# A change to a kernel

A Trainium2 kernel in raw Bass. Each change is traced through the code before it is run; then its result is given, and at the end why.

## The inputs

From the reference program:

~~~python
D_MODEL = 1024
BATCH = 1
SEQ = 512
DEPTH = 2
A_HEADS = 4
A_HEAD_DIM = 64
A_WIDTH = A_HEADS * 2 * A_HEAD_DIM
Q_BLOCK = 128
B_WIDTH = 512
B_GROUPS = 4
B_GROUP_DIM = B_WIDTH // B_GROUPS
B_CHUNK = 128
C_HEADS = 8
C_HEAD_DIM = 64
C_WIDTH = C_HEADS * C_HEAD_DIM
C_PATTERNS = ((128, 1), (512, 4), (2048, 16))
C_BLOCK = 128
N_BRANCH = 3
BRANCH_WIDTH = 512
IN_COLS = 4 * A_WIDTH + 3 * B_WIDTH + 4 * C_WIDTH + N_BRANCH * D_MODEL
ROPE_THETA = 500000.0
ROPE_FRAC = 4
EPS = 1e-6
HEAD_DIM = 64
GROUP_HEADS = 4
GROUP_WIDTH = GROUP_HEADS * HEAD_DIM
N_GROUPS = 4
MIX_WIDTH = N_GROUPS * GROUP_WIDTH
BLOCK = 128
NEG_INF = -1e30
FOX_H = GROUP_HEADS
FOX_BIAS_INIT = 3.0
MLA_H = GROUP_HEADS
MLA_Q_RANK = D_MODEL // 4
MLA_KV_RANK = D_MODEL // 8
MLA_NOPE = HEAD_DIM
MLA_ROPE = HEAD_DIM // 2
MLA_V = HEAD_DIM
ROPE_THETA_2 = 10000.0
SB_H = GROUP_HEADS
SWA_H = GROUP_HEADS
SWA_KV_H = 2
WINDOW = 128
D_FF = ((8 * D_MODEL + 767) // 768) * 256
ALPHA = (2.0 * DEPTH) ** 0.25
def setup_inputs(seed=0):
    out = dict(first_inputs(seed))
    for name, value in second_inputs(seed + 1).items():
        if name != "x":
            out[name + "_2"] = value
    return out
def setup_inputs(seed=0):
    import zlib
    import numpy as np
    out = dict(_drawn_inputs(seed))
    spreads = {}
    factors = {'lam_k1': 2.705,
     'lam_q2': 2.928,
     'subln_g': 3.949,
     'sgu_ln_g': 7.19,
     'sgu_ln_b': 8.0,
     'fox_b_f_2': 64.0,
     'mla_g_q_2': 8.0,
     'mla_g_kv_2': 7.242,
     'swa_sinks_2': 7.216,
     'mix_g_2': 5.257}
    for name, (base, spread) in spreads.items():
        noise = np.random.default_rng([zlib.crc32(name.encode()), seed]).standard_normal(out[name].shape)
        drawn = base * np.exp(spread * noise) if base else spread * noise
        out[name] = __import__('jax').numpy.asarray(drawn.astype(out[name].dtype))
    for name, factor in factors.items():
        out[name] = (out[name] * factor).astype(out[name].dtype)
    return out
~~~

## The kernel

This version passes the check below. Parts that the changes do not touch are left out, as marked.

~~~python
import math
from contextlib import ExitStack
import concourse.bass as bass
from concourse import mybir
F32 = mybir.dt.float32
F32R = mybir.dt.float32r
I32 = mybir.dt.int32
ALU = mybir.AluOpType
ACT = mybir.ActivationFunctionType
AX = mybir.AxisListType
DEPTH = 2
SEQ = 512
D = 1024
P = 128
NB = SEQ // P
# ... lines 16 to 23 left out
HD = 64
# ... lines 25 to 33 left out
B2_PACKED = (("wq0",), ("wk",), ("wv",), ("cq0",), ("cq1",), ("wq1",), ("ckv",), ("kr",), ("uq0", "uqr", "uk0", "uv0"), ("sq0",),
# ... lines 35 to 49 left out
C_INV = C_SEL + 4 * P
C_KEEP = C_INV + 8
M_CAUSAL, M_STRICT = 0, P
M_MULT = 2 * P
M_WIDTH = M_MULT + SEQ
P1_NORM, P1_SUBLN, P1_LAM, P1_INIT, P1_KEEP = 0, 8, 9, 9 + 4 * HD, 10 + 4 * HD
P1_COLS = 11 + 4 * HD
P2_GQ, P2_GKV, P2_MIX, P2_BF, P2_SINK = 0, 2, 3, 11, 12
P2_GIN, P2_BIN, P2_G1, P2_B1 = 16, 24, 32, 40
P2_COLS = 48
COLS = max(P1_COLS, P2_COLS)
ROWP = 2048
class Steps:
    def __init__(self, eng, sem):
        self.eng, self.sem, self.n = eng, sem, 0
    def __call__(self, ins):
        ins.then_inc(self.sem, 1)
        self.n += 1
        return self.n
    def wait(self, value=None):
        self.eng.wait_ge(self.sem, self.n if value is None else value)
TOTAL1 = {"unit_done": B1_UNITS, "tile_out0": 20 + 3 * KD, "tile_out1": 20 + 3 * KD, "tok_ready": 3 * (NB - 1), "tok_out": 2 * NB,
          "r_ready": 16, "r_out": 16, "rot_loaded0": 64 * N_ATT, "rot_loaded1": 64 * N_ATT, "qk_ready": 2 * N_ATT, "qk_placed": 96 * N_ATT,
          "scores_ready": 64, "max_ready": 64, "probs_ready": 64, "probs_normed": 32, "t_ready": 48, "t_out": 48,
          "pv_done": 32, "o_out": N_ATT, "sq_ready": N_A, "rs_ready": N_A, "z_ready": 4 + N_ATT, "v_ready": NB,
# ... lines 75 to 81 stand in the diff
          "latent_ready": 3, "gu_ready": 22}
class Counts:
    def __init__(self, names, stage):
        self.names, self.ones, self.twos = names, min(stage, DEPTH), max(stage - DEPTH, 0)
    def __call__(self, sem, value):
        name = self.names.get(sem.num, "")
        return self.ones * TOTAL1.get(name, 0) + self.twos * TOTAL2.get(name, 0) + value
def program(nc, x_in, pos_in, const_in, mask_in, swa_in, rope2_in, col_in, w_in, row1_in,
            row2_in, out):
    ctx = ExitStack()
    with ctx:
        base = nc.sbuf_base
        top = [(base + 31) // 32 * 32]
        addr = {}
        def sb(name, shape, dt=F32, at=None):
            size = 4
            for s in shape[1:]:
                size *= s
            offset = top[0] if at is None else at
            addr[name] = offset
            if at is None:
                top[0] += (size + 31) // 32 * 32
            return nc.alloc_sbuf_tensor_at(name, shape, dt, offset=offset)
        names = {}
# ... lines 106 to 143 left out
        rope_b = sb("rope_b", [P, SEQ])
# ... lines 145 to 173 left out
        k_lo = [[sb(f"k_lo{2 * i + m}", [P, SEQ], F32R, at=at) for m, at in enumerate(pair)]
                for i, pair in enumerate(((addr["ks0"], addr["ks1"]), (addr["rope_b"], addr["const"] + 4 * C_SEL)))]
        q_lo = sb("q_lo", [P, SEQ], F32R, at=addr["qs0"])
        sq_tmp = rope_b
        sq_hi = sb("sq_hi", [P, SEQ], F32R, at=addr["rope_b"])
# ... lines 179 to 205 left out
        small_done = sem("small_done")
        unit_done = sem("unit_done")
        tile_out = [sem(f"tile_out{b}") for b in range(2)]
        tok_ready = sem("tok_ready")
        tok_out = sem("tok_out")
# ... lines 211 to 223 left out
        r_ready = sem("r_ready")
        r_out = sem("r_out")
        rot_loaded = [sem(f"rot_loaded{i}") for i in range(2)]
        rot_cleared = sem("rot_cleared")
        qk_ready = sem("qk_ready")
# ... lines 229 to 256 left out
        gate_in = sem("gate_in")
        key_placed = sem("key_placed")
        rope_split = sem("rope_split")
# ... lines 260 to 277 left out
        KR_AT = B2_RING.index(("kr",))
        KR_UNITS = [first_unit(DEPTH + layer) + KR_AT for layer in range(DEPTH)]
        EXCHANGED = {B2_WO + 3: B2_WO + 4, B2_WO + 4: B2_WO + 3}
        def stored_at(n):
# ... lines 282 to 284 left out
            n += EXCHANGED.get(unit, unit) - unit
# ... lines 286 to 303 left out
        def block_of(h, half, tb):
            return h[:, 4 * half:4 * half + 4, tb * P:(tb + 1) * P]
        def by_k(bank):
            return bank[:, :].rearrange("p (k t) -> p k t", t=P)
        def normed(e, tb, half):
            return (NB + 1) * e + tb + 1 + (half if tb == NB - 1 else 0) - 1 if e else tb + 1
        def place(e, tb, half):
            return 2 * NB * e + (2 * tb + half if e else NB * half + tb) + 1
        def entry_transpose(pe, e, tb, src, halves=(0, 1)):
# ... lines 313 to 318 left out
            for half in halves:
                if half and e and tb == NB - 1:
                    pe.wait_ge(norm_in, normed(e, tb, 1))
                for k in range(4):
                    last = nc.tensor.transpose(entry_banks(e, tb)[half][:, k * P:(k + 1) * P],
                                               src[:, (4 * half + k) * P:(4 * half + k + 1) * P], ident)
                last.then_inc(xt_ready, 1)
        def entry_hi(act, e, tb, halves=(0, 1)):
            for half in halves:
                act.wait_ge(xt_ready, place(e, tb, half))
                nc.scalar.activation(block_of(h_hi, half, tb), by_k(entry_banks(e, tb)[half]), ACT.Copy).then_inc(xt_hi, 1)
        def entry_lo(dve, e, tb, halves=(0, 1)):
            for half in halves:
                dve.wait_ge(xt_hi, place(e, tb, half))
                nc.vector.tensor_tensor(block_of(h_lo, half, tb), by_k(entry_banks(e, tb)[half]),
                                        block_of(h_hi, half, tb).bitcast(F32), ALU.subtract).then_inc(xt_lo, 1)
# ... lines 335 to 365 left out
        def tile_part(pe, n, b, before, ks, kt=KD, mov=None, at=0, done=unit_done):
# ... lines 367 to 406 left out
        def tok_unit(pe, n0, j, units, kts, st_hi, st_lo, before, banks=TOK):
            split_wait(pe, n0 + j)
            for tb in range(NB):
                if j == 0 and before:
                    pe.wait_ge(tok_out, before - NB + tb + 1)
                last = tok_block(n0 + j, j, tb, kts, st_hi, st_lo, banks)
                if j == units - 1 and tb < NB - 1:
                    last.then_inc(tok_ready, 1)
# ... lines 415 to 419 left out
        def tok_group_by_block(pe, n0, units, kts, st_hi, st_lo, before, operand, after, banks=TOK):
# ... lines 421 to 425 left out
        def tok_rest_by_block(pe, n0, units, kts, st_hi, st_lo, after, banks=TOK):
            for tb in range(NB):
# ... lines 428 to 433 left out
                if tb < NB - 1:
                    last.then_inc(tok_ready, 1)
                after(tb)
        def tok_wait(dve, before, tb, n_end):
            if tb < NB - 1:
                dve.wait_ge(tok_ready, before + tb + 1)
# ... lines 440 to 485 left out
        def masked_max(bank, mask, to, low):
            return nc.vector.tensor_tensor_reduce(out=to, in0=bank, in1=mask, scale=-1.0, scalar=3.0e38,
# ... lines 488 to 492 left out
        SWA, MLA, SB, FOX = range(4)
        KIND = (SWA, SWA, MLA, MLA, SB, SB, FOX, FOX)
        SOFTMAX = {0: 0, 1: 1, 2: 2, 3: 3, 6: 4, 7: 5}
        SB0 = KIND.index(SB)
# ... lines 497 to 501 left out
        PARTS, ENDS = {}, {}
        queue = [(name, k) for name in B2_TILES[3:] for k in range(B2_KT.get(name, KD))]
        for step in range(STEPS):
            for half in range(2):
                PARTS[step, half], queue = queue[:QUOTA[step][half]], queue[QUOTA[step][half]:]
                ENDS[step, half] = [name for name, k in PARTS[step, half] if k == B2_KT.get(name, KD) - 1]
        assert not queue
        TILE = {name: t for t, name in enumerate(B2_TILES)}
        WHERE = {}
        DONE = {}
        for n, unit in enumerate(B2_RING):
            at = 0
            for name in unit:
                WHERE[name] = (n, at)
                at += B2_KT.get(name, KD)
                before = sum(signal is small_done for signal, _ in DONE.values())
                DONE[name] = (unit_done, n + 1) if name == unit[-1] else (small_done, before + 1)
        PREFIX = {SWA: "w", MLA: "u", SB: "s", FOX: "f"}
        LATE = {0: "wv", 2: "cq", 4: "ckv", 7: "uv0", 10: "uv1", 11: "e1", 14: "sv0", 18: "sv1", 19: "e3",
                22: "fv0", 27: "e5", 28: "fv1"}
        R2 = {name: i for i, name in enumerate([LATE[step] for step in sorted(LATE)] + ["e7"])}
        ROTATE2 = {5: "kr", 6: "qr"}
        GATE_STEP = 13
        rot2 = {"kr": rope_b, "qr": nrm}
        STACK = 3 * 32
# ... lines 527 to 533 stand in the diff
        assert len(R1) == TOTAL1["r_out"] and len(R2) == TOTAL2["r_out"]
        assert sum(signal is small_done for signal, _ in DONE.values()) == TOTAL2["small_done"]
        vw_t = ext[3][:, :].rearrange("p (b c) -> p b c", c=P)
        DEST = {"wq0": wq_t[0], "wq1": wq_t[1], "wk": wk_t, "ckv": ckv_t, "cq0": cq_t[0], "cq1": cq_t[1],
                "kr": raw_t[0], "uqr": raw_t[1], "uq0": qs[0], "uq1": qs[1], "uk0": ks[0], "uk1": ks[1],
                "sq0": wq_t[0], "sq1": cq_t[0], "sk0": wk_t, "sk1": ckv_t,
                "fq0": qs[0], "fq1": qs[1], "fk0": ks[0], "fk1": ks[1],
                "wv": raw_t[1], "uv0": raw_t[0], "uv1": raw_t[1], "sv0": raw_t[0], "sv1": raw_t[1],
                "fv0": raw_t[0], "fv1": raw_t[1]}
        def q_name(a):
            return f"{PREFIX[KIND[a]]}q{a % 2}"
        def k_name(a):
            return "wk" if KIND[a] == SWA else f"{PREFIX[KIND[a]]}k{a % 2}"
        def v_name(a):
            return "wv" if KIND[a] == SWA else f"{PREFIX[KIND[a]]}v{a % 2}"
        def v_of(a):
            return vw_t if KIND[a] == SWA else vs[a % 2]
        def head_of(a, m):
            i = a % 2
            return i + 2 * m if KIND[a] == SWA else 2 * i + m
        def first_key(a, qb):
            return max(0, qb - 1) * P if KIND[a] == SWA else 0
        def u_of(a, qb, m):
            return 8 * SOFTMAX[a] + 2 * qb + m
        def w_of(a, j):
            return 8 * (a - SB0) + 2 * j
        def banks(a, qb):
            if KIND[a] == SB:
                return (S, T)[qb % 2]
            return PT if a == N_ATT - 1 and qb % 2 == 0 else S
        def probs_at(a, qb):
            return sz if KIND[a] == FOX and qb % 2 else prob
# ... lines 566 to 573 left out
        assert not any(PARTS[step, half] for step in range(TAIL, STEPS) for half in range(2))
        OUT_FILL = {TAIL + 2: 0, TAIL + 3: 1}
        OUT_AT = (ext[0], ext[1], ext[0], ext[1], ext[0], ext[1], ext[3], rope_a)
        def step_before(a, qb, steps=1):
            return divmod(NB * a + qb - steps, NB) if NB * a + qb >= steps else None
        def is_sb(step):
            return step >= 0 and KIND[step // NB] == SB
        mla_scale = (HD + HD // 2) ** -0.5
        def sync_program(sp):
# ... lines 583 to 588 left out
                    gates = stored_at(n) - KR_AT + GATES_AT
                    for unit, cols in ((stored_at(n), slice(32, P)), (gates, slice(0, 32))):
                        sp.dma_start(raw[:, :, cols], w_in[unit, :, :].rearrange("p (k c) -> p k c", c=P)[:, :, cols]) \
                          .then_inc(raw_loaded[r % RAW], 16)
                    return
                sp.dma_start(raw_w[r % RAW][:, :], w_in[stored_at(n), :, :]).then_inc(raw_loaded[r % RAW], 16)
            def load_extra(e, freed):
                sp.wait_ge(unit_done, freed)
                for i in range(2):
                    n = FIRST_OF[e] + i
                    sp.dma_start(raw_of(n), w_in[stored_at(n), :, :]).then_inc(extra_loaded[i], 16)
            sp.dma_start(const[:, 0:2 * P], const_in[:, 0:2 * P]).then_inc(ident_loaded, 16)
            sp.dma_start(colp[:, :], col_in[0, :, :]).then_inc(cols_loaded, 16)
            for tb in range(NB):
                sp.dma_start(x[:, tb, :], x_in[tb * P:(tb + 1) * P, :]).then_inc(x_loaded[tb], 16)
                if tb < 2:
                    load(tb)
            load(2)
            load(3)
            sp.dma_start(cos[:, :].bitcast(I32), pos_in.partition_broadcast(P)).then_inc(pos_loaded, 16)
            sp.dma_start(const[:, C_INV:C_KEEP], const_in[:, C_INV:C_KEEP]).then_inc(inv_loaded, 16)
            sp.dma_start(const[:, 2 * P:C_SEL], const_in[:, 2 * P:C_SEL]).then_inc(params_loaded, 16)
            sp.dma_start(rowp[:, :], row1_in[0, :, :]).then_inc(rows_loaded, 16)
            sp.dma_start(causal[:, SEQ - P:SEQ], mask_in[:, M_CAUSAL:M_CAUSAL + P]).then_inc(masks_loaded, 16)
# ... lines 613 to 621 stand in the diff
                    for which, tile in enumerate("qk"):
                        if head_unit(tile, f) == n:
                            sp.wait_ge(tile_out[n % 2], at(tile_out[n % 2], before1(n) + 1))
                            exchange(rot_t[which], raw_t[which], which, HD, 8)
            def place1(at, n):
                for f in range(N_ATT):
                    for which, tile in enumerate("qk"):
                        if head_unit(tile, f) == n:
                            sp.wait_ge(qk_ready, at(qk_ready, 2 * f + which + 1))
                            for m in range(2):
                                own, other = slice(HD * m, HD * m + HD), slice(HD * (1 - m), HD * (2 - m))
                                dst = (k_two if which else q_two)[f % 2][m]
                                src = dst if which else q_lo
                                sp.dma_start(dst[other, :].bitcast(F32), src[own, :].bitcast(F32)).then_inc(qk_placed, 16)
                                if which:
                                    lo = k_lo[f % 2][m]
                                    sp.dma_start(lo[other, :].bitcast(F32), lo[own, :].bitcast(F32)).then_inc(qk_placed, 16)
            def exchange2(at, n):
                for which, (name, tile) in enumerate((("kr", "kr"), ("qr", "uqr"))):
                    if WHERE[tile][0] == n:
                        t = TILE[tile]
                        sp.wait_ge(tile_out[t % 2], at(tile_out[t % 2], t // 2 + 1))
                        exchange(rot2[name], raw_t[which], which, 32, 16, 0 if which else 32)
                        if which:
                            sp.wait_ge(qk_ready, at(qk_ready, 1))
                            sp.dma_start(z_t[0:32, :], z_t[32:64, :]).then_inc(key_placed, 16)
            def place2(at, n):
                for i in range(2):
                    if WHERE["uqr"][0] + 1 + i == n:
                        sp.wait_ge(rope_split, at(rope_split, 2))
                        if i == 0:
                            sp.dma_start(kr_two[0:32, :].bitcast(F32), kr_two[32:64, :].bitcast(F32)).then_inc(stack_placed[0], 16)
                        for m in range(2):
                            j = 2 * m + i
                            for to, of in ((0, qr_hi), (32, qr_lo), (64, qr_hi)):
                                sp.dma_start(qr_two[j][to:to + 32, :].bitcast(F32), of[32 * j:32 * j + 32, :].bitcast(F32)) \
                                  .then_inc(stack_placed[i], 16)
            for stage in range(2 * DEPTH):
                layer, n0 = stage % DEPTH, first_unit(stage)
                at = Counts(names, stage)
                for n in range(n0 if stage else RAW, first_unit(stage + 1)):
# ... lines 663 to 686 left out
                    elif n == n0 + B2_FFN + 2 and stage + 1 < 2 * DEPTH:
                        sp.dma_start(colp[:, :], col_in[stage + 1, :, :]).then_inc(cols_loaded, 16)
                    elif n == n0 + B2_WO + 4:
                        load_extra(ENTRY_FF[layer], n0 + B2_WO + 2)
                    elif n == first_unit(stage + 1) - 4 and stage + 1 < 2 * DEPTH:
                        load_extra(ENTRY2[layer + 1], n0 + B2_PART[1])
                    elif n == n0 + B2_FFN + 6:
# ... lines 694 to 730 left out
        def tensor_block1(pe, layer):
            at, n0, e = Counts(names, layer), layer * B1_UNITS, ENTRY1[layer]
            def v_block(j, tb):
# ... lines 734 to 739 left out
                elif j == NB - 1:
                    last.then_inc(tok_ready, 1)
# ... lines 742 to 782 left out
            def mix(g):
                pe.wait_ge(vb_ready, at(vb_ready, 2 * NB))
                if g:
                    pe.wait_ge(r_out, at(r_out, g))
# ... lines 787 to 789 left out
                last.then_inc(r_ready, 1)
            def tile1(n, half):
                tile_part(pe, n0 + n, n % 2, at(tile_out[n % 2], before1(n)), range(4 * half, 4 * half + 4))
            for g in range(4):
                for j in range(2):
                    for half in range(2):
                        tile1(B1_UZ + 2 * g + j, half)
                if g:
                    mix(g - 1)
            def v_transpose(f):
                n = head_unit("v", f)
                pe.wait_ge(tile_out[n % 2], at(tile_out[n % 2], before1(n) + 1))
                pe.wait_ge(r_out, at(r_out, R1["v", f]))
                for b in range(NB):
                    last = nc.tensor.transpose(R[:, b * P:(b + 1) * P], raw_t[0][:, b * P:(b + 1) * P], ident)
                last.then_inc(r_ready, 1)
            def sum_squares(a):
                pe.wait_ge(sq_ready, at(sq_ready, a + 1))
                pe.wait_ge(r_out, at(r_out, R1["sum", a]))
                nc.tensor.matmul(R[:, :], ones_r[:, :], act_hi[:, 9, :], start=True, stop=False)
                nc.tensor.matmul(R[:, :], ones_r[:, :], sq_lo[:, :], start=False, stop=True).then_inc(r_ready, 1)
# ... lines 811 to 834 left out
            def pv(a, qb):
                if qb == 0:
                    pe.wait_ge(r_out, at(r_out, R1["v", a] + 1))
# ... lines 838 to 848 left out
            def fill(a, qb, half):
                if fill_of(a, qb):
                    tile1(head_unit(*fill_of(a, qb)), half)
# ... lines 852 to 868 left out
            def gate_early(step):
                if step in GATE_EARLY:
                    if 0 in GATE_EARLY[step]:
                        pe.wait_ge(r_out, at(r_out, R1["v", LAST] + 1))
                    gate(0, 0, GATE_EARLY[step])
            for tile, f in (("q", 0), ("k", 0), ("v", 0), ("q", 1)):
# ... lines 875 to 878 left out
                elif tile == "q":
                    mix(3)
                tile1(n, 1)
            for a in range(N_ATT):
                for qb in range(NB):
# ... lines 884 to 896 left out
                    use, f = LATE1.get((a, qb), (None, 0))
                    if use == "v":
                        v_transpose(f)
                    elif use == "sum":
# ... lines 901 to 930 left out
            tok_group_by_block(pe, n0 + B1_OUT + 4, 4, KD, mrg_hi, mrg_lo, at(tok_out, NB), (merged, at(merged, 0)), after)
        def scalar_block1(act, st, layer):
# ... lines 933 to 955 left out
            else:
                cast_to(act, n0 + 1)
                for tb in range(NB):
                    act.wait_ge(tok_out, at(tok_out, tb - NB + 1))
# ... lines 960 to 972 left out
            for tb in range(NB):
                if tb < NB - 1:
                    act.wait_ge(tok_ready, at(tok_ready, tb + 1))
# ... lines 976 to 981 left out
                elif layer == 0 and tb == NB - 1:
# ... lines 983 to 1010 left out
            def raw_copy(tile, f):
                n = head_unit(tile, f)
                act.wait_ge(unit_done, n0 + n + 1)
                if tile == "q" and f:
                    act.wait_ge(r_ready, at(r_ready, R1["v", f - 1] + 1))
                elif tile == "k" and f:
                    act.wait_ge(qk_ready, at(qk_ready, 2 * f))
                elif tile == "v":
                    act.wait_ge(qk_ready, at(qk_ready, 2 * f + 1))
                nc.scalar.activation(raw_t[tile == "k"][:, :], PT[n % 2][:, :], ACT.Copy,
                                     scale=HD ** -0.5 if tile == "q" else 1.0).then_inc(tile_out[n % 2], 1)
            def v_copy(f):
                act.wait_ge(r_ready, at(r_ready, R1["v", f] + 1))
                if f >= 2:
                    act.wait_ge(pv_done, at(pv_done, 4 * (f - 1)))
                nc.scalar.activation(vs[f % 2][:, :, :], R[:, :].rearrange("p (b c) -> p b c", c=P), ACT.Copy) \
                  .then_inc(r_out, 1)
# ... lines 1028 to 1040 left out
            def output_rstd(a):
                act.wait_ge(r_ready, at(r_ready, R1["sum", a] + 1))
                nc.scalar.activation(nrm[:, :], R[:, :], ACT.Ln, scale=1.0 / P, bias=EPS).then_inc(r_out, 1)
                act.wait_ge(r_out, at(r_out, R1["sum", a] + 1))
# ... lines 1045 to 1071 left out
            for a in range(N_ATT):
                for qb in range(NB):
# ... lines 1074 to 1081 left out
                    if LATE1.get(before, ("", 0))[0] == "v":
# ... lines 1083 to 1085 left out
                    if before:
                        pT_copy(*before)
                        if LATE1.get(before, ("", 0))[0] == "sum":
# ... lines 1089 to 1115 left out
        def first_entry(dve, e, n, lam_dots):
# ... lines 1117 to 1120 left out
            def norm_half(tb, half):
                rms_scale(dve, e, tb, slice(SEQ * half, SEQ * (half + 1)), norm_in if half else first_half)
# ... lines 1123 to 1146 left out
        def vector_block1(dve, st, layer):
            at, n0, e = Counts(names, layer), layer * B1_UNITS, ENTRY1[layer]
            def residual(tb, c=1):
                if layer:
                    tok_wait(dve, at(tok_ready, (NB - 1) * (c - 2)), tb, n0)
                    cols = slice(c * SEQ, (c + 1) * SEQ)
                    nc.vector.tensor_tensor(x[:, tb, cols], x[:, tb, cols], TOK[tb][:, :], ALU.add).then_inc(tok_out, 1)
# ... lines 1154 to 1230 left out
            for g in range(4):
# ... lines 1232 to 1237 left out
                elif layer == 0 and g == 1:
                    fixed_tables()
                dve.wait_ge(r_ready, at(r_ready, g + 1))
                bias = rowp[:, 2 * SEQ + g * P:2 * SEQ + (g + 1) * P].unsqueeze(1).to_broadcast([P, NB, P])
                nc.vector.tensor_tensor(rope_a[:, :].rearrange("p (c t) -> p c t", c=NB),
                                        R[:, :].rearrange("p (c t) -> p c t", c=NB), bias, ALU.add).then_inc(r_out, 1)
                dve.wait_ge(r_out, at(r_out, g + 1))
# ... lines 1245 to 1253 left out
            def rotate(tile, f):
                which = "qk".index(tile)
                dve.wait_ge(rot_loaded[which], at(rot_loaded[which], 64 * (f + 1)))
                two = (k_two if which else q_two)[f % 2]
                if which or f:
                    dve.wait_ge(qk_ready, at(qk_ready, 2 * f + which))
# ... lines 1260 to 1267 left out
                if which:
# ... lines 1269 to 1274 left out
                    last.then_inc(qk_ready, 1)
                else:
                    nc.vector.tensor_tensor(q_lo[:, :], rope_a[:, :], two[0][:, :].bitcast(F32), ALU.subtract) \
                      .then_inc(qk_ready, 1)
# ... lines 1279 to 1330 left out
            for a in range(N_ATT):
                for qb in range(NB):
# ... lines 1333 to 1339 left out
                    elif fill_of(*before):
# ... lines 1341 to 1345 left out
                    elif qb == 1 and a > N_A:
                        epilogue(a - 1, False)
                    elif qb == 3 and a > N_A:
# ... lines 1349 to 1377 left out
            for tb in range(NB):
                tok_wait(dve, at(tok_ready, NB - 1), tb, n0 + B1_OUT + 4)
                nc.vector.tensor_tensor(x[:, tb, 0:SEQ], x[:, tb, 0:SEQ], TOK[tb][:, :], ALU.add).then_inc(tok_out, 1)
        def tensor_block2(pe, layer):
            at, n0, e, ff = Counts(names, DEPTH + layer), first_unit(DEPTH + layer), ENTRY2[layer], ENTRY_FF[layer]
            def part(name, ks):
                t, (n, pos), kt, mov = TILE[name], WHERE[name], B2_KT.get(name, KD), None
# ... lines 1385 to 1393 left out
            def r_free(name):
                if R2[name]:
                    pe.wait_ge(r_out, at(r_out, R2[name]))
            def v_transpose(name):
# ... lines 1398 to 1401 left out
                last.then_inc(r_ready, 1)
            def sum_squares(name, squares):
# ... lines 1404 to 1411 left out
                last.then_inc(r_ready, 1)
            def operands_wait(a):
                tile_wait(q_name(a))
                tile_wait(k_name(a))
                if KIND[a] == FOX:
                    pe.wait_ge(gate_ready, at(gate_ready, 1))
                elif KIND[a] == MLA:
                    pe.wait_ge(qk_ready, at(qk_ready, 2))
                    pe.wait_ge(key_placed, at(key_placed, 16))
            def bank_wait(a, qb, m):
                if KIND[a] == SB:
# ... lines 1423 to 1427 left out
                    elif w == 2:
                        pe.wait_ge(t_out, at(t_out, u_of(SB0 - 1, NB - 1, 1) + 1))
                    else:
                        pe.wait_ge(sb_prob, at(sb_prob, w - 2))
                elif (a, qb) == (SB0 + 2, 0):
                    pe.wait_ge(sb_prob, at(sb_prob, w_of(a - 1, NB - 1)))
                elif (a, qb) == (N_ATT - 1, 0):
                    tile_wait([name for name in B2_TILES if TILE[name] % 2 == m][-1])
                elif a == N_ATT - 1:
                    pe.wait_ge(max_ready, at(max_ready, u_of(*step_before(a, qb, 2), m) + 1))
                elif a or qb:
                    pe.wait_ge(max_ready, at(max_ready, u_of(*step_before(a, qb), m) + 1))
            def scores(a, qb):
                kind, k0, k1 = KIND[a], first_key(a, qb), (qb + 1) * P
                nk, block_q = k1 - k0, slice(qb * P, (qb + 1) * P)
                if qb == 0:
                    operands_wait(a)
                q, k = DEST[q_name(a)], DEST[k_name(a)]
                S = banks(a, qb)
                for m in range(2):
                    bank_wait(a, qb, m)
                    rows = slice(HD * m, HD * m + HD)
                    last = nc.tensor.matmul(S[m][:, 0:nk], q[rows, block_q], k[rows, k0:k1], start=True, stop=(kind == SWA))
                    if kind == SWA:
                        last.then_inc(scores_ready, 1)
                for m in range(2):
                    h = head_of(a, m)
                    if kind == FOX:
# ... lines 1456 to 1462 stand in the diff
                    elif kind == MLA:
                        r0 = HD * m + 32 * (a % 2)
                        r = slice(r0, r0 + 32)
                        nc.tensor.matmul(S[m][:, 0:nk], qr_t[r, block_q], z_t[r, 0:nk], start=False, stop=True,
                                         tile_position=(r0, 0)).then_inc(scores_ready, 1)
            def probs_transpose(a, qb, m):
                u, nk = u_of(a, qb, m), (qb + 1) * P - first_key(a, qb)
                pe.wait_ge(probs_normed, at(probs_normed, u // 2 + 1))
                if u >= 2:
                    pe.wait_ge(t_out, at(t_out, u - 1))
                for b in range(nk // P):
                    last = nc.tensor.transpose(T[m][:, b * P:(b + 1) * P], pn[m][:, b * P:(b + 1) * P], ident)
                last.then_inc(t_ready, 1)
            def v_wait(a):
                pe.wait_ge(r_out, at(r_out, R2[v_name(a)] + 1))
                if a:
                    pe.wait_ge(o_out, at(o_out, a))
            def pv(a, qb):
                if qb == 0:
                    v_wait(a)
                b0 = first_key(a, qb) // P
                for m, b in head_block_order(2, range(b0, qb + 1), KIND[a] == FOX):
                    if b == b0:
                        pe.wait_ge(t_out, at(t_out, u_of(a, qb, m) + 1))
                    rows = slice(HD * m, HD * m + HD)
# ... lines 1488 to 1533 left out
            def fill(step, half):
                for name in dict.fromkeys(name for name, k in PARTS[step, half]):
                    part(name, [k for other, k in PARTS[step, half] if other == name])
            def late_work(name):
                if name == "cq":
                    sum_squares(name, sz[0])
                elif name == "ckv":
                    sum_squares(name, z_t)
                elif name[0] == "e":
# ... lines 1543 to 1550 left out
            for step in range(STEPS):
                if step < AHEAD_FROM:
                    step_scores(step)
                elif step + 1 < STEPS:
# ... lines 1555 to 1558 left out
                if step in OUT_FILL:
# ... lines 1560 to 1562 left out
                    pe.wait_ge(r_out, at(r_out, R2["fv1"] + 1))
# ... lines 1564 to 1591 left out
            for tb in range(NB):
                if tb == NB - 1:
                    pe.wait_ge(r_out, at(r_out, R2["e7"] + 1))
# ... lines 1595 to 1598 left out
            for tb in range(NB):
                last = tok_block(n0 + B2_WO + 4, 3, tb, KD, act_hi, act_lo, WO_BANKS[0])
                last.then_inc(tok_ready if tb < NB - 1 else unit_done, 1)
# ... lines 1602 to 1608 left out
            for hf in range(2):
# ... lines 1610 to 1617 left out
                for c in range(2):
# ... lines 1619 to 1621 left out
                    if hf and c:
                        tok_group_by_block(pe, at_unit, *args, at(tok_out, NB * g), operand, after_ff)
                    else:
                        tok_group(pe, at_unit, *args, at(tok_out, NB * g), operand)
        def scalar_block2(act, st, layer):
# ... lines 1627 to 1629 left out
            for tb in range(NB):
                if layer == 0:
                    act.wait_ge(tok_out, at(tok_out, tb - NB + 1))
# ... lines 1633 to 1647 left out
            def tile_copy(name):
                t = TILE[name]
                done_wait(name)
                if name == "uv0":
                    act.wait_ge(qk_ready, at(qk_ready, 1))
                elif name == "uv1":
                    act.wait_ge(qk_ready, at(qk_ready, 2))
# ... lines 1655 to 1659 left out
            def v_copy(name):
                act.wait_ge(r_ready, at(r_ready, R2[name] + 1))
                if name[0] in "sf":
                    a = KIND.index(SB if name[0] == "s" else FOX) + int(name[2])
                    act.wait_ge(pv_done, at(pv_done, NB * (a - 1)))
                dst = vw_t if name == "wv" else vs[int(name[2])][:, :, :]
                nc.scalar.activation(dst, R[:, :].rearrange("p (b c) -> p b c", c=P), ACT.Copy).then_inc(r_out, 1)
            def rstd(name, dst, width):
                act.wait_ge(r_ready, at(r_ready, R2[name] + 1))
                nc.scalar.activation(dst[:, :], (S[1] if name == "e7" else R)[:, :], ACT.Ln, scale=1.0 / width, bias=EPS).then_inc(r_out, 1)
                act.wait_ge(r_out, at(r_out, R2[name] + 1))
# ... lines 1671 to 1683 left out
            def softmax_exp(a, qb, m):
                u, nk, c = u_of(a, qb, m), (qb + 1) * P - first_key(a, qb), 2 * qb + m
                act.wait_ge(max_ready, at(max_ready, u + 1))
                if KIND[a] == SWA:
# ... lines 1688 to 1726 left out
            def gate_log():
                act.wait_ge(gate_in, at(gate_in, 1))
# ... lines 1729 to 1741 left out
            for step in range(STEPS):
                a, qb = divmod(step, NB)
                ended = ENDS.get((step - 1, 1), [])
                tiles_out(ended)
                late = LATE.get(step - 1, "")
# ... lines 1747 to 1750 left out
                elif late == "ckv":
                    rstd("ckv", z_t, P)
                elif late[:1] == "e":
# ... lines 1754 to 1756 left out
                if LATE.get(step) == "ckv":
# ... lines 1758 to 1763 left out
                if LATE.get(step) == "cq":
# ... lines 1765 to 1768 left out
                elif step:
# ... lines 1770 to 1819 left out
        def residual_sum(dve, before, n_end, c, scale, tb, sums, banks=TOK):
# ... lines 1821 to 1823 left out
            nc.vector.scalar_tensor_tensor(out=x[:, tb, cols], in0=x[:, tb, cols], scalar=scale,
                                           in1=banks[tb][:, :], op0=ALU.mult, op1=ALU.add, **acc).then_inc(tok_out, 1)
        def centre(dve, done, tb):
            dve.wait_ge(tok_out, done)
            nc.vector.tensor_scalar(small[:, 52 + tb:53 + tb], small[:, 2 * tb:2 * tb + 1],
                                    small[:, 2 * tb + 1:2 * tb + 2], -1.0 / D, ALU.add, ALU.mult).then_inc(ln_centre, 1)
        def last_down(dve, layer):
            at, n_end, g = Counts(names, DEPTH + layer), first_unit(DEPTH + layer + 1), 5
            def one(tb):
                residual_sum(dve, at(tok_ready, (NB - 1) * g), n_end, 1, 1.0, tb, True)
                centre(dve, at(tok_out, NB * g + tb + 1), tb)
                dve.wait_ge(ln_centre, NB * LN2[layer] + tb + 1)
            return one
        def vector_block2(dve, st, layer):
            at, n0, e, ff = Counts(names, DEPTH + layer), first_unit(DEPTH + layer), ENTRY2[layer], ENTRY_FF[layer]
            def last_out(tb):
                tok_wait(dve, at(tok_ready, -(NB - 1)), tb, n0)
                nc.vector.tensor_tensor(x[:, tb, SEQ:D], x[:, tb, SEQ:D], TOK[tb][:, :], ALU.add).then_inc(tok_out, 1)
            if layer == 0:
                dve.wait_ge(final_loaded, 16)
                rms_entry(dve, e, n0, last_out)
            else:
                ln_entry(dve, st, e, LN2[layer - 1], n0, last_down(dve, layer - 1))
            dve.wait_ge(cols_loaded, 16 * (DEPTH + layer + 1))
            if layer == 0:
                dve.wait_ge(sel_loaded, 16)
                st(nc.vector.tensor_copy(sel_r[:, :], const[:, C_SEL:C_SEL + 4 * P]))
                dve.wait_ge(rope2_loaded, 32)
                st.wait(st(nc.vector.tensor_reduce(rot_sign, rope2, AX.X, ALU.add)))
                st(nc.vector.tensor_scalar(sin[:, :], sin[:, :], rot_sign, -1.0, ALU.mult, ALU.mult))
            for h in range(4):
                st(nc.vector.tensor_scalar(small[:, 48 + h:49 + h], colp[:, P2_SINK + h:P2_SINK + h + 1], -1.0, None, ALU.mult))
            st.wait()
            def row_max(a, qb, m):
                u, c = u_of(a, qb, m), 2 * qb + m
                nm = small[:, 24 + c:25 + c]
                nk = (qb + 1) * P - first_key(a, qb)
                dve.wait_ge(scores_ready, at(scores_ready, u + 1))
                if u >= 2:
                    dve.wait_ge(probs_normed, at(probs_normed, u // 2 - (KIND[a] == FOX and not is_sb(NB * a + qb - 1))))
                if (a, qb) == (SB0 + 2, 0):
                    dve.wait_ge(sb_sp, at(sb_sp, TOTAL2["sb_sp"]))
                elif (a, qb) == (SB0 + 2, 1):
                    dve.wait_ge(sb_cum, at(sb_cum, TOTAL2["sb_cum"]))
                mask = swa[:, head_of(a, m), 2 * P - nk:2 * P] if KIND[a] == SWA else causal[:, SEQ - nk:SEQ]
                top_ = masked_max(banks(a, qb)[m][:, 0:nk], mask, probs_at(a, qb)[m][:, 0:nk], nm)
                if KIND[a] != SWA:
                    top_.then_inc(max_ready, 1)
                    return
                st.wait(st(top_))
                h = head_of(a, m)
                nc.vector.tensor_tensor(nm, nm, small[:, 48 + h:49 + h], ALU.min).then_inc(max_ready, 1)
            def normalise(a, qb):
                u, nk = u_of(a, qb, 0), (qb + 1) * P - first_key(a, qb)
                l, r = small[:, 32 + 2 * qb:34 + 2 * qb], small[:, 40:42]
                dve.wait_ge(probs_ready, at(probs_ready, u + 2))
                if NB * a + qb > TAIL:
                    dve.wait_ge(probs_normed, at(probs_normed, u // 2))
                if KIND[a] == SWA:
                    st.wait(st(nc.vector.tensor_tensor(l, l, small[:, 44:46], ALU.add)))
                st.wait(st(nc.vector.reciprocal(r, l)))
                if u:
                    dve.wait_ge(t_ready, at(t_ready, u))
                if (a, qb) == (SB0 + 2, 0):
                    dve.wait_ge(sb_cum, at(sb_cum, TOTAL2["sb_cum"]))
                st.wait(st(nc.vector.tensor_scalar(pn[0][:, 0:nk], probs_at(a, qb)[0][:, 0:nk], small[:, 40:41], None, ALU.mult)))
# ... lines 1890 to 1896 stand in the diff
                nc.vector.tensor_tensor(dst[:, :], rope_a[:, :], rot[:, :], ALU.add).then_inc(qk_ready, 1)
            def split_key():
                high, low = slice(32, 64), slice(64, 96)
                st(nc.vector.tensor_copy(kr_two[high, :], z_t[high, :]))
                st.wait(st(nc.vector.tensor_copy(kr_two[low, :], z_t[low, :])))
                nc.vector.tensor_tensor(kr_two[low, :], z_t[low, :], kr_two[low, :].bitcast(F32), ALU.subtract).then_inc(rope_split, 1)
            def split_query():
                st.wait(st(nc.vector.tensor_copy(qr_hi[:, :], qr_t[:, :])))
                nc.vector.tensor_tensor(qr_lo[:, :], qr_t[:, :], qr_hi[:, :].bitcast(F32), ALU.subtract).then_inc(rope_split, 1)
            def scaled_split(src, gain, rs, i, ready, count):
                st.wait(st(nc.vector.scalar_tensor_tensor(out=ytmp[:, :], in0=src[:, :], scalar=gain, in1=rs[:, :],
                                                          op0=ALU.mult, op1=ALU.mult)))
                st.wait(st(nc.vector.tensor_copy(act_hi[:, i, :], ytmp[:, :])))
                nc.vector.tensor_tensor(act_lo[:, i, :], ytmp[:, :], act_hi[:, i, :].bitcast(F32), ALU.subtract) \
                  .then_inc(ready, 1)
                dve.wait_ge(ready, at(ready, count))
            def query_latents(i):
                scaled_split(cq_t[i], colp[:, P2_GQ + i:P2_GQ + i + 1], sz[0], 8 + i, latent_ready, 1 + i)
            def group_norm(t):
                if t % 2 == 0:
                    dve.wait_ge(rs_ready, at(rs_ready, SQUARES[f"e{t + 1}"]))
                scaled_split(OUT_AT[t], colp[:, P2_MIX + t:P2_MIX + t + 1], nrm, t, y_ready, t + 1)
            def gate_logits():
                t = TILE["kr"]
                dve.wait_ge(tile_out[t % 2], at(tile_out[t % 2], t // 2 + 1))
                nc.vector.tensor_scalar(sz[0][0:4, :], raw_t[0][0:4, :], colp[0:4, P2_BF:P2_BF + 1], -1.0,
                                        ALU.add, ALU.mult).then_inc(gate_in, 1)
# ... lines 1924 to 1934 left out
            def sb_softplus_sum(a, j):
# ... lines 1936 to 1938 left out
                elif w == 2:
# ... lines 1940 to 1969 left out
            for step in range(STEPS):
                a, qb = divmod(step, NB)
                late, made = LATE.get(step, ""), LATE.get(step - 1, "")
                ended = ENDS.get((step - 1, 1), [])
                if "kr" in ended:
# ... lines 1975 to 1977 left out
                elif step <= TAIL:
                    row_max(a, qb, 0)
                    row_max(a, qb, 1)
                if LATE.get(step - 2) == "cq":
                    query_latents(1)
                for name in (*ENDS.get((step - 1, 0), []), *ended):
                    if step < TAIL:
                        next_split(name)
                if made == "cq":
                    normalise(a, qb)
                if is_sb(step) and qb == 0:
                    if a > SB0:
                        dve.wait_ge(sb_cum, at(sb_cum, w_of(a, 0)))
                    sb_clear()
                elif is_sb(step):
                    sb_add(*divmod(step - 1, NB))
                if made == "cq":
                    dve.wait_ge(rs_ready, at(rs_ready, SQUARES["cq"]))
                    query_latents(0)
                elif made == "ckv":
                    dve.wait_ge(rs_ready, at(rs_ready, SQUARES["ckv"]))
                    scaled_split(ckv_t, colp[:, P2_GKV:P2_GKV + 1], z_t, 10, latent_ready, 3)
                if ROTATE2.get(step - 1) == "kr":
                    rotate("kr", 0, z_t)
                elif ROTATE2.get(step - 1) == "qr":
                    rotate("qr", 1, qr_t)
                for tile, steps in ((0, 1), (1, 2)):
                    squared = LATE.get(step - steps, "")
                    if squared in ("e1", "e3"):
                        group_norm(int(squared[1]) - 1 + tile)
                if TAIL <= step < STEPS - 1:
                    row_max(N_ATT - 1, step + 1 - (STEPS - NB), 0)
# ... lines 2010 to 2021 stand in the diff
                    add_and_split(LATE[step + 1])
                if "kr" in ENDS[step, 0]:
                    gate_logits()
                if step == GATE_STEP + 1:
                    gate_sums()
                if step == TAIL:
                    split_to(dve, n0 + B2_WO + 2)
            group_norm(4)
            group_norm(5)
            split_to(dve, n0 + B2_WO + 3)
            add_and_split("e7")
            split_to(dve, n0 + B2_WO + 4)
            group_norm(6)
            group_norm(7)
            split_to(dve, n0 + B2_WO + 7)
            def last_mix(tb):
                residual_sum(dve, at(tok_ready, NB - 1), n0 + B2_WO + 8, 1, ALPHA, tb, True, WO_BANKS[1])
                centre(dve, at(tok_out, NB + tb + 1), tb)
                dve.wait_ge(ln_centre, NB * LN1[layer] + tb + 1)
            for tb in range(NB):
                residual_sum(dve, at(tok_ready, 0), n0 + B2_WO + 5, 0, ALPHA, tb, True, WO_BANKS[0])
            ln_entry(dve, st, ff, LN1[layer], n0 + B2_FFN, last_mix)
            for hf in range(2):
                units, tiles = n0 + B2_PART[hf], FF_PARTS[hf]
                done = [tiles_before + FF_FIRST[hf] for tiles_before in MIX_TILES]
# ... lines 2047 to 2057 left out
                for c in range(2 - hf):
                    g, end = 2 + 2 * hf + c, units + 2 * tiles + tiles // 2 * (c + 1)
                    split_to(dve, end + 1)
                    for tb in range(NB):
                        dve.wait_ge(tok_out, at(tok_out, NB * g))
                        residual_sum(dve, at(tok_ready, (NB - 1) * g), end, c, 1.0 if hf else ALPHA, tb, hf == 1)
# ... lines 2064 to 2138 left out
def _block2_units(np, w_in, w_uq, w_ukv, w_o, w_gate, w_up, w_down):
# ... lines 2140 to 2142 left out
    tiles = {"gates": cat(cols(768, 4), np.zeros((D, P - 4), w_in.dtype)),
             "wk": cols(2212), "wv": cols(2340), "ckv": cols(1028), "cq0": cols(772), "cq1": cols(900),
             "kr": cat(*[cols(1156, 32)] * 4), "uqr": q3[:, [0, 2, 1, 3], HD:].reshape(2 * P, P)}
# ... lines 2146 to 2153 left out
    for names in B2_PACKED:
        parts = [_t_unit(np, tiles[name])[:, :B2_KT.get(name, KD) * P] for name in names]
# ... lines 2156 to 2170 left out
def _constants(np):
# ... lines 2172 to 2178 left out
    for at, width, half in ((C_ROPE1, HD, HD // 8), (C_ROPE2, 32, 16)):
        for p in range(P):
            d = p % width
            if d < half:
                c[p + half, at + p] = -1
            elif d < 2 * half:
                c[p - half, at + p] = 1
# ... lines 2186 to 2252 left out
~~~

## The check

Each version is built for the chip and then run in the instruction-level simulator with its race detector on. The run must end, and the outputs must be finite and agree with the reference within bounds. A version can fail by a data race, a semaphore race, a deadlock, NaN or inf, wrong values, a read of memory that it has not written, or a refusal by the build. The simulator fills memory that was never written with NaN and refuses most reads of bytes that still belong to an earlier tile.

## Change 1, to the kernel above

~~~diff
--- before.py
+++ after.py
@@ -75,7 +75,7 @@
           "vb_ready": 2 * NB, "y_ready": 12, "merged": KD, "stat_ready": 1, "lam_exp": 2,
           "sq_parts": N_A}
 TOTAL2 = {"unit_done": B2_UNITS, "tile_out0": MIX_TILES[0] + 22, "tile_out1": MIX_TILES[1] + 22,
-          "tok_ready": 6 * (NB - 1), "tok_out": 6 * NB, "small_done": 5, "r_ready": 13, "r_out": 13, "rot_loaded0": 128, "rot_loaded1": 128, "gate_in": 1, "key_placed": 16, "stack_placed0": 112, "stack_placed1": 96, "rope_split": 2, "qk_ready": 2,
+          "tok_ready": 6 * (NB - 1), "tok_out": 6 * NB, "small_done": 5, "r_ready": 13, "r_out": 13, "rot_loaded0": 96, "rot_loaded1": 128, "gate_in": 1, "key_placed": 16, "stack_placed0": 112, "stack_placed1": 96, "rope_split": 2, "qk_ready": 2,
           "scores_ready": 48, "max_ready": 48, "probs_ready": 48, "probs_normed": 24, "t_ready": 48, "t_out": 48,
           "pv_done": 32, "o_out": 8, "sq_ready": 6, "sq_parts": 5, "rs_ready": 6, "y_ready": 8, "sb_scores": 16,
           "sb_ln": 16, "sb_sp": 16, "sb_cum": 16, "sb_sum": 12, "sb_prob": 16, "gate_ln": 1, "gate_ready": 1,
@@ -527,7 +527,7 @@
         qr_two, kr_two = [act_hi[:, 4 + j, :] for j in range(4)], act_lo[:, 4, :]
         qr_hi, qr_lo = act_lo[:, 5, :], act_lo[:, 6, :]
         def stacked(a, qb):
-            return KIND[a] == MLA and (a % 2 == 1 or qb >= 2)
+            return KIND[a] == MLA and (a % 2 == 1 or qb == NB - 1)
         SQUARES = {"cq": 1, "ckv": 2, "e1": 3, "e3": 4, "e5": 5, "e7": 6}
         TWO_SQUARES = {"cq": 1, "e1": 2, "e3": 3, "e5": 4, "e7": 5}
         V_TILES = ("wv", "uv0", "uv1", "sv0", "sv1", "fv0", "fv1")
@@ -613,9 +613,8 @@
             sp.dma_start(mult[:, :], mask_in[:, M_MULT:M_MULT + SEQ]).then_inc(masks_loaded, 16)
             sp.dma_start(sbmask[:, :], mask_in[:, M_STRICT:M_STRICT + P]).then_inc(masks_loaded, 16)
             def exchange(dst, src, which, width, half, first=0):
-                for r in range(0, P, width):
-                    r0 = max(r, first)
-                    for to, of in ((r, r0 + half), (r + half, r0)):
+                for r in range(first, P, width):
+                    for to, of in ((r, r + half), (r + half, r)):
                         sp.dma_start(dst[to:to + half, :], src[of:of + half, :]).then_inc(rot_loaded[which], 16)
             def exchange1(at, n):
                 for f in range(N_ATT):
@@ -1456,7 +1455,7 @@
                         nc.tensor.matmul(S[m][:, 0:nk], sel_r[:, h * P:(h + 1) * P], cum_r[:, 0:nk],
                                          start=False, stop=True).then_inc(scores_ready, 1)
                     elif stacked(a, qb):
-                        if m == 0 and qb in (0, 2):
+                        if m == 0 and (qb == 0 or a % 2 == 0):
                             pe.wait_ge(stack_placed[a % 2], at(stack_placed[a % 2], (112, 96)[a % 2]))
                         nc.tensor.matmul(S[m][:, 0:nk], qr_two[2 * m + a % 2][0:STACK, block_q], kr_two[0:STACK, 0:nk],
                                          start=False, stop=True).then_inc(scores_ready, 1)
@@ -1890,7 +1889,7 @@
                 nc.vector.tensor_scalar(pn[1][:, 0:nk], probs_at(a, qb)[1][:, 0:nk], small[:, 41:42], None, ALU.mult) \
                   .then_inc(probs_normed, 1)
             def rotate(name, buf, dst):
-                dve.wait_ge(rot_loaded[buf], at(rot_loaded[buf], 128))
+                dve.wait_ge(rot_loaded[buf], at(rot_loaded[buf], 128 if name == "qr" else 96))
                 rot = rot2[name]
                 st(nc.vector.tensor_tensor(rope_a[:, :], raw_t[buf][:, :], cos[:, :], ALU.mult))
                 st.wait(st(nc.vector.tensor_tensor(rot[:, :], rot[:, :], sin[:, :], ALU.mult)))
@@ -2010,12 +2009,10 @@
                     row_max(N_ATT - 1, step + 1 - (STEPS - NB), 1)
                 if not is_sb(step) and made != "cq":
                     normalise(a, qb)
-                if ROTATE2.get(step - 1) == "kr":
-                    dve.wait_ge(qk_ready, at(qk_ready, 1))
-                    split_key()
-                elif ROTATE2.get(step - 1) == "qr":
+                if ROTATE2.get(step - 1) == "qr":
                     dve.wait_ge(qk_ready, at(qk_ready, 2))
                     split_query()
+                    split_key()
                 if late == "cq":
                     add_squares("cq", *sz)
                 elif LATE.get(step + 1, "")[:1] == "e":
~~~

### Trace

1. The hunks, in order.
- H1: `TOTAL2["rot_loaded0"]` 128 to 96.
- H2: `stacked` holds for a=2 only at qb=3 (before: qb 2 and 3); a=3 unchanged. Touches `S`, `qr_t`, `z_t`, `qr_two`, `kr_two`.
- H3: `exchange` loops `range(first, P, width)`; touches `rot2["kr"]` = `rope_b`, `rot_loaded[0]`.
- H4: the PE wait on `stack_placed[a % 2]` is taken at `m == 0 and (qb == 0 or a % 2 == 0)`.
- H5: `rotate` waits for 96 on "kr", 128 on "qr".
- H6: `split_key()` moves from step 6 to step 7, behind `split_query()`; the wait `qk_ready >= 1` goes with the removed branch.

2. H3, the "kr" call `exchange(rot2[name], raw_t[which], which, 32, 16, 32)`.
Old loop: r = 0, 32, 64, 96 with r0 = 32, 32, 64, 96. For r=0: `rope_b[0:16] <- raw[48:64]`, `rope_b[16:32] <- raw[32:48]`. Eight DMAs, 128, all partitions written.
New loop: r = 32, 64, 96. Writes 32:48, 48:64, 64:80, 80:96, 96:112, 112:128. Six DMAs, 96. Partitions 0:32 of `rope_b` get no DMA.
The other calls have first=0 ("qr", and `exchange1` with width 64, half 8), so their DMAs are as before: 8 and 4.

3. H1 and H5, counts. Block 1 leaves `rot_loaded0` at 2·64·8 = 1024. Stage 2 waits 1024+96 = 1120, stage 3 waits 1024+96+96 = 1216. Each is the full total of the six DMAs, so no partial count meets it. `rot_loaded1` stays at 128 per stage. The counts agree.

4. Does `rotate("kr")` read bytes that nobody wrote? It runs `tensor_tensor(rot[:, :], rot[:, :], sin[:, :], ALU.mult)` over all 128 partitions, so it reads `rope_b[0:32]` under the name `rope_b`. Other names share the address: `sq_hi` and `k_lo2` are both allocated `at=addr["rope_b"]`. In `k_lo`, pair i=1 is `(addr["rope_b"], addr["const"] + 4 * C_SEL)`, so `k_lo[1][0]` lies exactly on `rope_b`.

5. Who writes those bytes last before step 6 of block 2? In block 1, `place1` for the "k" tile of f uses `lo = k_lo[f % 2][m]` with `own = slice(64m, 64m+64)`. For f=7 (N_ATT = 8, from `KIND`), m=0: own = 0:64, DMA `lo[64:128] <- lo[0:64]`. So `k_lo2[0:64]` was written as `k_lo2` before that DMA, by the block-1 `rotate` whose body is left out. `sq_tmp = rope_b` and `sq_hi` serve the sum of squares, but `sum_squares(a)` of block 1 reads `act_hi[:, 9, :]` and `sq_lo`, not them. No printed line of block 2 writes `rope_b` before the exchange: the "cq" squares go to `sz`, the "ckv" squares to `z_t`. Lines such as `add_squares` and the block-1 rope tables are left out; a write of `rope_b[0:32]` there cannot be excluded or assumed.

6. What the old loop shows. The `kr` tile's first 32 columns hold the gates (`(gates, slice(0, 32))`, and `gate_logits` reads `raw_t[0][0:4, :]`), so partitions 0:32 of the rotated key are never used: `z_t[0:32] <- z_t[32:64]` overwrites them. The old code still spent two DMAs, through `r0 = max(r, first)`, on filling `rope_b[0:32]` with a copy of valid data. Their only effect was to make the full-width read legal. With them gone, in stage 2 the read meets bytes that on the printed lines were last written as the F32R tensor `k_lo2`. The simulator refuses most reads of bytes that still belong to an earlier tile. This is the failing access, at step 6 of the first block-2 layer.

7. If the read were let through, do values change? The stale data are finite low parts of keys. The product lands in `z_t[0:32]`, then the `key_placed` DMA, issued after `qk_ready >= 1`, overwrites it before `operands_wait` (`key_placed >= 16`). `split_key` reads only 32:96. No wrong value would follow from it. Ordering against old block-1 readers is far in the past, behind a whole output stage.

8. H6, removed wait. `split_key` reads `z_t`, written by `rotate("kr")`, whose last add increments `qk_ready` to 1. At step 7 the branch waits `qk_ready >= 2`, which on one semaphore incremented in order by the same engine covers 1. The DMA into `z_t[0:32]` reads 32:64, and `split_key` reads 32:96: disjoint write. Closed by the wait for 2.

9. H6, neighbours and `rope_split`. `split_query` ends with a write to `qr_lo` (`act_lo[:, 6, :]`) and increments 1; `split_key` writes `kr_two` (`act_lo[:, 4, :]`), a different slice, and increments 2. `place2` waits `rope_split >= 2` before any placement DMA, which needs both splits in either order. Inside `split_key` the `st.wait` before the subtract is unchanged. Moving the write of `act_lo[:, 4, :]` later only lengthens its distance from earlier readers.

10. H2 and H4. For a=2: qb 0, 1 unstacked as before; qb=2 now unstacked, reading `qr_t[r, block_q]` and `z_t[r, 0:384]` with r0 = 0 or 64, ordered by `operands_wait(2)` at qb=0. qb=3 stacked, m=0, a%2=0: waits 112 on `stack_placed[0]` (7 DMAs). For a=3, qb=0: waits 96 on `stack_placed[1]`; `kr_two[0:32]` was already waited for at (2,3) on the same engine. Every stacked read stays behind its wait.

11. Is `qr_t` or `z_t` overwritten before step 10 reads it? `z_t` is written by `rstd("ckv")` at step 5 and by `rotate` at step 6; the next printed DVE work at steps 8 to 10 does not name it. Where `qr_t` is allocated is left out, so a later reuse cannot be traced. The unstacked read at step 9 already lived through most of that span.

12. Deadlock? The SP waits `rope_split >= 2` at the same unit as before, and the count reached 2 at step 7 in the old code too. The PE's first stack wait moves later, from step 10 to 11. No new cycle appears.

13. Weighing. Counts, waits and the reordered splits close. The open fault is the full-width read of `rope_b` in `rotate("kr")`, whose partitions 0:32 lost their writer and on the printed lines last belong to `k_lo2`. It is met on every schedule at step 6 of stage 2, ahead of any possible race on `qr_t` at step 10. The forecast is a refused read of another tensor's bytes; a pass needs a left-out write under the name `rope_b`.

Verdict before the run: it reads memory that it has not written, or goes out of bounds (chance of passing: 35 in 100).

### Result

The version read memory that it had not written, or went out of bounds.

~~~text
RuntimeError: Attempt to read data for sbuf tensor rope_b_102 (id: 59) accessed memory that's potentially conflicting with
  - k_lo2_144 (line 104, 
~~~

## Trying a fix

Step 6 found it: the message's `rope_b_102` read is `rotate("kr")` meeting `rope_b[0:32]`, still owned by `k_lo2_144`; the message is cut after that. The closing add reads `rot` full width too. Both must start at partition 32, leaving the six DMAs alone.

~~~diff
--- before.py
+++ after.py
@@ -1893,6 +1893,12 @@
                 rot = rot2[name]
                 st(nc.vector.tensor_tensor(rope_a[:, :], raw_t[buf][:, :], cos[:, :], ALU.mult))
-                st.wait(st(nc.vector.tensor_tensor(rot[:, :], rot[:, :], sin[:, :], ALU.mult)))
-                nc.vector.tensor_tensor(dst[:, :], rope_a[:, :], rot[:, :], ALU.add).then_inc(qk_ready, 1)
+                rows = (slice(0, P),) if name == "qr" else (slice(32, 64), slice(64, P))
+                for r in rows:
+                    st(nc.vector.tensor_tensor(rot[r, :], rot[r, :], sin[r, :], ALU.mult))
+                st.wait()
+                for r in rows[:-1]:
+                    st.wait(st(nc.vector.tensor_tensor(dst[r, :], rope_a[r, :], rot[r, :], ALU.add)))
+                r = rows[-1]
+                nc.vector.tensor_tensor(dst[r, :], rope_a[r, :], rot[r, :], ALU.add).then_inc(qk_ready, 1)
             def split_key():
                 high, low = slice(32, 64), slice(64, 96)
~~~

Every read of `rope_b` under "kr" now stays in 32:128, which the six DMAs fill. `z_t[0:32]` keeps older data until the `key_placed` DMA writes it, before the PE reads it. `qk_ready` still rises once per rotation, and the first add is waited for through `st`. The remaining risk is the longer life of `qr_t` and `z_t` to step 10, since their allocations and some later writers are left out. A pass is likelier than not. Chance of passing: 77 in 100.

The patched version passed the check.

The run confirms that no refused read remains and that the counts agree. The patched version was not run on a chip. The patch cures the fault: the multiply and the add no longer read the bytes that the exchange leaves unwritten under the name `rope_b`. For "kr" it gives up one multiply and one add over all partitions for two of each, with a wait on the first add. "Both must start at partition 32" is too strong even with the six DMAs kept: an ordered write of `rope_b[0:32]` under that name before the multiply would also serve.

## Why change 1 failed

The deciding rule comes from the message and the simulator: most reads, this one among them, are refused while the bytes still belong to another tensor at that address, even where the result is not used. Before the change, `range(0, P, width)` protected the full-width multiply and add in `rotate`, because the "kr" exchange then wrote every partition of `rope_b` that they read; `r0 = max(r, first)` only chose the source of partitions 0:32.

Going by the code, only the checker objects: the stale product is overwritten before use (not run on a chip).

The trace in hindsight. Steps 2, 4 and 6 decided the case and hold. Step 5 rested on left-out lines, both for the write of `k_lo2[0:64]` and for whether something else rewrote `rope_b[0:32]`; the message settles that the bytes still counted as those of `k_lo2`. Step 11 rested on the left-out allocation of `qr_t`; the patched version keeps the unstacked read at step 10, so the simulator found no fault there, which says nothing about the chip.

To carry over. When a change drops writes into part of a tensor that shares its address with another (`at=addr[...]`), list every later read under that name and check that every byte it spans was written under that name after the other tensor's last write there, even where the result is discarded.
